# A change to a kernel

A Trainium2 kernel in raw Bass. Each change is traced through the code before it is run; then its result is given, and at the end why.

## The inputs

From the reference program:

~~~python
D_MODEL = 1024
BATCH = 1
SEQ = 256
DEPTH = 1
DEC_BATCH = 1
DEC_SEQ = 1024
PAST_LEN = 128
N_META = 16
RWKV_HEADS = 8
RWKV_HEAD_DIM = 64
RWKV_WIDTH = RWKV_HEADS * RWKV_HEAD_DIM
DIFF_HEADS = 4
DIFF_QK_DIM = 64
DIFF_V_DIM = 2 * DIFF_QK_DIM
DIFF_WIDTH = DIFF_HEADS * DIFF_V_DIM
MIX_WIDTH = RWKV_WIDTH + DIFF_WIDTH
DIFF_QK_WIDTH = DIFF_HEADS * 2 * DIFF_QK_DIM
IN_WIDTH = 3 * RWKV_WIDTH + 2 * DIFF_QK_WIDTH + DIFF_WIDTH
DECAY_LORA = 64
AAA_LORA = 64
GATE_LORA = 160
CONV_WIDTH = 3
ROPE_THETA = 500000.0
ROPE_DIMS = DIFF_QK_DIM // 4
D_FF = -(-8 * D_MODEL // (3 * 256)) * 256
Q_BLOCK = 128
NORM_EPS = 1e-6
GN_EPS = 64e-5
DECAY_SCALE = math.exp(-0.5)
kernel_name = "hymba_rwkv7_diffattn_encoder"
~~~

The reference program's inputs, by name, type and shape:

~~~text
x_prompt: float32 [1, 256, 1024]
x_sample: float32 [1, 1024, 1024]
meta_tokens: float32 [16, 1024]
ln1_g: float32 [1, 1024]
w_in: float32 [1, 1024, 3072]
conv_rkv: float32 [1, 3, 1536]
mix_w: float32 [1, 2, 1024]
mix_a: float32 [1, 2, 1024]
mix_g: float32 [1, 1024]
decay_w0: float32 [1, 2, 512]
decay_w1: float32 [1, 2, 1024, 64]
decay_w2: float32 [1, 2, 64, 512]
aaa_a0: float32 [1, 2, 512]
aaa_a1: float32 [1, 2, 1024, 64]
aaa_a2: float32 [1, 2, 64, 512]
gate_g1: float32 [1, 1024, 160]
gate_g2: float32 [1, 160, 512]
k_k: float32 [1, 512]
k_a: float32 [1, 512]
r_k: float32 [1, 8, 64]
lnx_g: float32 [1, 512]
lnx_b: float32 [1, 512]
q_norm_g: float32 [1, 64]
k_norm_g: float32 [1, 64]
diff_lambdas: float32 [1, 4, 64]
subln_g: float32 [1, 128]
w_out: float32 [1, 1024, 1024]
ln2_g: float32 [1, 1024]
w_gate: float32 [1, 1024, 2816]
w_up: float32 [1, 1024, 2816]
w_down: float32 [1, 2816, 1024]
~~~

## The kernel

This version passes the check below. Parts that the changes do not touch are left out, as marked.

~~~python
import math
from contextlib import ExitStack
import numpy as np
import concourse.bass as bass
from concourse import mybir
from concourse.alu_op_type import AluOpType as ALU
F32 = mybir.dt.float32
F32R = mybir.dt.float32r
ACT = mybir.ActivationFunctionType
AX_X = mybir.AxisListType.X
ds = bass.ds
P = 128
D = 1024
META = 16
LEN_A, LEN_B = META + 256, META + 1024
TOK = LEN_A + LEN_B
KT = D // P
# ... lines 18 to 22 left out
CH = 64
CH_A, CH_B = -(-LEN_A // CH), -(-LEN_B // CH)
CHUNKS = CH_A + CH_B
PAD_B = CH_A * CH
PTOK = CHUNKS * CH
TT = -(-TOK // P)
RW = 512
FT = RW // P
HEADS = 4
# ... lines 32 to 37 left out
BLK = 32
GS = 4
NG = -(-CHUNKS // GS)
UNITS = GS * 2 * FT
EACH = 2 * FT
# ... lines 43 to 47 left out
VRUNS = [(0, 2, P), (2, 3, LEN_A % P), (3, 11, P), (11, 12, LEN_B % P)]
PCOLS = {}
_at = 0
# ... lines 51 to 56 left out
def shape_constants():
# ... lines 58 to 74 left out
        before = s[:, None] < t[None, :] if d == 0 else s[:, None] > t[None, :]
# ... lines 76 to 80 left out
    swap = np.zeros((P, P), np.float32)
# ... lines 82 to 89 left out
    cos, sin = np.ones((P, TOK), np.float32), np.zeros((P, TOK), np.float32)
# ... lines 91 to 102 left out
SCOLS, _at = {}, 0
for _name, _a in SMALL.items():
    SCOLS[_name] = (_at, _a.shape[1])
    _at += _a.shape[1]
NSMALL = _at
SMALL_ARRAY = np.concatenate(list(SMALL.values()), axis=1)
SCRATCH_KIND = "Internal"
PRIMED = 2
AHEAD_M = 2
class Ctx(ExitStack):
    def __init__(self, nc, stage):
        super().__init__()
        self.nc, self.stage, self.sems = nc, stage, []
    def sb(self, name, shape, dtype=F32):
# ... lines 117 to 122 stand in the diff
    def lend(self, sems):
        self.sems = [own for own in self.sems if all(own is not sem for sem in sems)]
        return sems
    def reset(self):
        self.nc.clear_and_free_semaphores(self.sems)
        self.nc.all_engine_barrier()
        self.sems = []
    def prime(self, eng, done=()):
        done = dict(done)
        for i, sem in enumerate(self.sems):
            eng.sem_inc(sem, PRIMED + done.get(i, 0))
    def place(self, sem):
        return [i for i, own in enumerate(self.sems) if own is sem][0]
class Chain:
    def __init__(self, eng, sem, base=0):
        self.eng, self.sem, self.base, self.n = eng, sem, base, 0
    def __call__(self, ins):
        self.n += 1
        ins.then_inc(self.sem, 1)
        self.eng.wait_ge(self.sem, PRIMED + self.base + self.n)
# ... lines 143 to 148 left out
        last = nc.tensor.matmul(out[:, w * head.shape[1]:(w + 1) * head.shape[1]], squares[:, w * P:(w + 1) * P], head,
                                start=True, stop=True)
    return last
def spread(nc, out, values, ident, tokens):
    for w in range(-(-tokens // P)):
        tn = min(P, tokens - w * P)
        last = nc.tensor.matmul(out[:, w * P:w * P + tn], values[:, w * P:(w + 1) * P], ident[:, 0:tn],
                                start=True, stop=True)
# ... lines 157 to 164 left out
def norm_project(nc, g):
# ... lines 166 to 168 left out
    with Ctx(nc, "pj") as c:
        packed = [c.sb(f"packed{s}", (P, KT, P)) for s in range(2)]
        w = [[c.sb(f"w{s}{part}", (P, KT, P), F32R) for part in ("high", "rest")] for s in range(2)]
        raw = [c.sb(f"raw{s}", (P, TOK)) for s in range(2)]
        mixed = [c.sb(f"mixed{s}", (P, TOK)) for s in range(2)]
        own = g.early[:, 0:4 * D].rearrange("p (s d) -> p s d", d=D)
        ident = g.ident
        ss, mean, rms, rstd = (c.sb(n, (P, TT)) for n in ("ss", "mean", "rms", "rstd"))
# ... lines 177 to 186 left out
        scaled, turned, taken, high, rest = (c.sem(n) for n in ("scaled", "turned", "taken", "high", "rest"))
        looped = list(c.sems)
# ... lines 189 to 198 left out
        with nc.Block() as block:
            @block.sync
            def _(sp):
                def load_x(t):
                    if t >= len(places):
                        sp.wait_ge(turned, PRIMED + 2 * (t - len(places) + LENT + 1))
# ... lines 205 to 218 left out
                sp.dma_start(ident[:, :], g.small_of("ident")).then_inc(ident_in, 16)
# ... lines 220 to 237 left out
            def _(pe):
                def turn(t):
                    pe.wait_ge(scaled, PRIMED + t + 1)
                    for b in range(2):
                        if t:
                            pe.wait_ge(taken, PRIMED + 2 * t + b - 1)
                        for k in range(KT // 2):
                            at = (b * KT // 2 + k) * P
# ... lines 246 to 278 left out
            def _(act):
# ... lines 280 to 282 left out
                def root(t):
                    act.wait_ge(averaged, PRIMED + t + 1)
                    nc.scalar.activation(rms[:, t:t + 1], mean[:, t:t + 1], ACT.Sqrt).then_inc(rooted, 1)
# ... lines 286 to 288 left out
                def high_part(t):
                    act.wait_ge(taken, PRIMED + 2 * t + 2)
                    at = slice(t * P, (t + 1) * P)
# ... lines 292 to 322 left out
            def _(dve):
# ... lines 324 to 334 left out
                def remainder(t):
                    dve.wait_ge(high, PRIMED + t + 1)
                    at = slice(t * P, (t + 1) * P)
# ... lines 338 to 380 left out
def lora_in(nc, g):
    SLOTS = 12
# ... lines 383 to 386 left out
    with Ctx(nc, "lo") as c:
# ... lines 388 to 398 left out
        loaded, factors, edges, summed = c.sem("loaded"), c.sem("factors"), c.sem("edges"), c.sem("summed")
# ... lines 400 to 406 left out
        with nc.Block() as block:
# ... lines 408 to 440 left out
            def _(dve):
# ... lines 442 to 445 left out
                nc.vector.tensor_copy(near[:, :, LEN_A - 1:LEN_A + 1], x[:, :, LEN_A - 2:LEN_A + 2:3]).then_inc(edges, 1)
                nc.vector.tensor_copy(near[:, :, 0:TOK:TOK - 1], x[:, :, 1:TOK - 1:TOK - 3]).then_inc(edges, 1)
                dve.wait_ge(factors, 2)
                dve.wait_ge(edges, 2)
                for j, (turn, k, name, d) in enumerate(ITEMS):
# ... lines 451 to 456 left out
                    at = mixed[j % SLOTS][:, :]
# ... lines 458 to 467 left out
            def _(pe):
# ... lines 469 to 506 left out
                pe.wait_ge(loaded, 16)
# ... lines 508 to 515 left out
            def _(act):
# ... lines 517 to 525 left out
                def keep(turn, parts, kept=copied):
# ... lines 527 to 534 left out
                    last.then_inc(kept, 1)
# ... lines 536 to 550 left out
                    weigh(j)
                keep(1, both(0, acc))
# ... lines 553 to 558 stand in the diff
        r, k, v = [g.r_first, c.sb("r1", (P, PTOK))], [g.k_first, c.sb("k1", (P, PTOK))], slots("v")
        w2 = [g.w2_first, c.sb("w21", (P, 2, P))]
        heads, head_sum, ident, first, keep = g.heads, g.head_sum, g.ident, g.first_sb, g.keep_sb
# ... lines 562 to 566 left out
        tot = c.sb("tot", (P, 2, CHUNKS))
        st = c.sb("st", (P, 2, 2 * TT))
        sx = [c.sb(f"sx{d}", (P, CHUNKS, 4, CH)) for d in range(2)]
        psa, psb, psq = c.ps("psa", (P, 3 * 512)), c.ps("psb", (P, 3 * 512)), c.ps("psq")
        zeroed, fixed = c.sem("zeroed"), c.sem("fixed")
        kr_in, v_in = ([c.sem(f"{n}{s}") for s in range(2)] for n in ("kr_in", "v_in"))
        squared, sums, floored, rooted, inverted, rows, spreads, normed = (
            c.sem(n) for n in ("squared", "sums", "floored", "rooted", "inverted", "rows", "spreads", "normed"))
        w_prod, a_prod, sig_w, sig_a, affine = (c.sem(n) for n in ("w_prod", "a_prod", "sig_w", "sig_a", "affine"))
        scanned, mirrored, sums_read, exped, ready = (c.sem(n) for n in ("scanned", "mirrored", "sums_read", "exped", "ready"))
        kd_ready, av_ready, kd_added, kd_summed, bonus_prod, bonus = (
# ... lines 578 to 583 stand in the diff
        KR, V = 80, 32
        PARTS = (slice(0, CHUNKS // 2), slice(CHUNKS // 2, CHUNKS))
        def kr_loaded(eng, f):
            if f:
                eng.wait_ge(kr_in[f % 2], KR * ((f + 1) // 2))
        c.callback(c.reset)
        with nc.Block() as block:
            @block.sync
            def _(sp):
                def load_kr(f):
# ... lines 594 to 597 left out
                    for n, t in ((1, k), (0, r)):
                        for a, ln, p in SEQS:
                            row = (n * FT + f) * P
                            sp.dma_start(t[s][:, p:p + ln], g.proj[row:row + P, a:a + ln]).then_inc(kr_in[s], 16)
                def load_v(f):
                    s = f % 2
                    for a, ln, p in SEQS:
                        row = (2 * FT + f) * P
                        sp.dma_start(v[s][:, p:p + ln], g.proj[row:row + P, a:a + ln]).then_inc(v_in[s], 16)
                def store_bonus(f):
                    sp.wait_ge(bonus, f + 1)
                    sp.dma_start(g.bonus[f * P:(f + 1) * P, :], bon[:, :]).then_inc(bonus_stored, 16)
                sp.wait_ge(zeroed, 5)
# ... lines 611 to 616 stand in the diff
                        if f + 1 < FT:
                            load_v(f + 1)
                    for d in both:
                        if (f, d) != (FT - 1, 1):
                            sp.wait_ge(ready, 2 * f + d + 1)
                            sp.dma_start(g.sx[d, f], sx[d][:, :, :, :].rearrange("p c x t -> p (c x t)")).then_inc(sx_stored[d], 16)
# ... lines 623 to 625 left out
                for i, chunks in enumerate(PARTS):
                    sp.wait_ge(ready, 2 * FT + i)
# ... lines 628 to 633 stand in the diff
                nc.gpsimd.memset(chunked(ex[0])[:, :, 0:1], 1.0).then_inc(zeroed, 1)
                for t in (k[1], r[1], *v):
# ... lines 636 to 641 stand in the diff
                    for lo in range(0, PTOK, 512):
                        hi = min(lo + 512, PTOK)
                        last = nc.tensor.matmul(ps[:, lo:hi], lhsT, rhs[:, lo:hi], start=True, stop=True)
                    last.then_inc(sem, 1)
                def for_w(f, d):
# ... lines 647 to 649 left out
                    elif f >= 2:
# ... lines 651 to 663 left out
                def spread_norms(f):
# ... lines 665 to 668 left out
                    spread(nc, psa, q, ident, PTOK).then_inc(spreads, 1)
# ... lines 670 to 693 left out
            def _(act):
# ... lines 695 to 699 left out
                def root(f):
                    act.wait_ge(floored, f + 1)
                    nc.scalar.activation(st[:, 0, :], st[:, 0, :], ACT.Sqrt).then_inc(rooted, 1)
                def to_rows(f):
                    act.wait_ge(inverted, f + 1)
                    nc.scalar.copy(q[:, :].rearrange("p (a b) -> p a b", b=HD), by_rows(st[:, 1, :], 2)).then_inc(rows, 1)
# ... lines 706 to 770 left out
            def _(dve):
# ... lines 772 to 800 left out
                def last_operands(f):
                    tt(g.etot[:, 1, f, :], tot[:, 1, :], keep[:, 1, :], ALU.mult)
                    dve.wait_ge(av_ready, 2 * f + 2)
                    for chunks in PARTS:
                        o = lambda x: sx[1][:, chunks, SLOT[1][x], :]
                        of = lambda t: chunked(t)[:, chunks, :]
# ... lines 807 to 862 left out
HALVES = (slice(0, CH), slice(CH, P))
QUADS = tuple(slice(BLK * q, BLK * (q + 1)) for q in range(P // BLK))
QTOK = TOK // len(QUADS)
# ... lines 866 to 870 left out
def substitute(nc, pool, at, inv, tmp, chain):
    PAIR = 2
# ... lines 873 to 877 left out
    for lo in range(0, NG, PAIR):
        grp = slice(lo, lo + PAIR)
        for j in range(BLK - 1):
            rows, cols = BLK - 1 - j, j + 1
            shape = [P, PAIR, rows, cols]
# ... lines 883 to 887 left out
def chunks_and_mix(nc, g):
    LAST, FIRSTS = CHUNKS - 1, CHUNKS // 2
    TILES, PAIRS = FIRSTS, EACH // 2
# ... lines 891 to 902 left out
    with Ctx(nc, "ch") as c:
        masks, same, decay, ident = g.masks, g.same, g.decay, g.turner
# ... lines 905 to 909 left out
        kept = c.sb("kept", (P, EACH, CH))
# ... lines 911 to 914 left out
        two = lambda name: [c.sem(f"{name}{d}") for d in range(2)]
        zeroed = c.sem("zeroed")
        ops_in = [[[c.sem(f"ops_in{d}{x}{s}") for s in range(3)] for x in range(2)] for d in range(2)]
        v_in = [[c.sem(f"v_in{d}{s}") for s in range(3)] for d in range(2)]
# ... lines 919 to 931 left out
        scaled, turned, gated_y, done = c.sem("scaled"), c.sem("turned"), c.sem("gated_y"), c.sem("done")
# ... lines 933 to 939 left out
        CHAN, TOKS = HALVES, HALVES[::-1]
# ... lines 941 to 948 left out
        with nc.Block() as block:
# ... lines 950 to 959 left out
                def load_v(d, n):
                    if n >= 3:
                        sp.wait_ge(s_done[d], n - 2)
                    at = chunk_at(d, n) * FT * CH
                    sp.dma_start(vs[n % 3][TOKS[d], d, :, :].rearrange("p (x f) t -> p x (f t)", x=2),
                                 g.vt_dram[:, at:at + FT * CH].rearrange("(x t) w -> t x w", x=2)).then_inc(v_in[d][n % 3], 16)
# ... lines 966 to 1113 left out
            def _(pool):
# ... lines 1115 to 1157 left out
                for m in range(LATE):
                    pool.wait_ge(gated_y, m + 1)
                    pool.wait_ge(shifted, gates_of(m))
                    for x in range(2):
                        at = TILES - 1 - m + x * (2 * m + 1)
# ... lines 1163 to 1165 left out
            def _(act):
                copy = nc.scalar.copy
# ... lines 1168 to 1211 left out
                def root(b):
                    lo, hi = BATCHES[b]
                    act.wait_ge(floored, b + 1)
                    nc.scalar.activation(st[:, 1, lo:hi, :], st[:, 0, lo:hi, :], ACT.Sqrt).then_inc(rooted, 1)
# ... lines 1216 to 1233 left out
            def _(dve):
# ... lines 1235 to 1253 left out
                def add_y(d, n):
                    dve.wait_ge(s_done[d], n + 1)
                    dve.wait_ge(bst_copied[d], n + 1)
                    if n < FIRSTS:
                        if n >= 2:
                            dve.wait_ge(y_moved[d][n % 2], 16 * (n // 2))
                        to = y_row[n % 2][TOKS[d], :, :]
                    else:
                        to = g.y_last[TOKS[d], n - FIRSTS, :, :]
                    tt(flat(to), to_state[d][TOKS[d], :], flat(bst[d][n % 2][TOKS[d], :, :]), ALU.add).then_inc(y_added[d], 1)
# ... lines 1264 to 1298 left out
                def shift(i):
                    k, lo, hi = GATES[i]
                    dve.wait_ge(gates, i + 1)
                    at = g.bon[:, k, lo:hi]
                    nc.vector.scalar_tensor_tensor(out=at, in0=at, scalar=par("lnx_b", k), in1=gate[i % 4][:, 0:hi - lo],
                                                   op0=ALU.add, op1=ALU.mult).then_inc(shifted, 1)
                def with_gate(m):
                    dve.wait_ge(turned, m + 1)
# ... lines 1307 to 1335 left out
                for m in range(LATE, TILES):
                    dve.wait_ge(gated_y, m + 1)
                    at = two_chunks(m)
                    tt(z[:, :, at, :], z[:, :, at, :], bonus[:, :, at, :], ALU.add).then_inc(done_late, 1)
# ... lines 1340 to 1358 stand in the diff
        room = g.vt[:, :, :, :].rearrange("p h w t -> p (h w t)")
        WIDTH = 2 * FT * 2 * CH
        ab = [[room[:, (2 * s + d) * WIDTH:(2 * s + d + 1) * WIDTH].rearrange("p (n f x t) -> p n f x t", n=2, f=FT, t=CH)
               for d in range(2)] for s in range(SLOTS)]
        psn, banks = c.ps("psn", (P, 3 * 512)), c.ps("banks", (P, BANKS * 512))
# ... lines 1364 to 1371 stand in the diff
            [c.sem(f"{n}{s}") for s in range(2)] for n in ("loaded", "swp_in", "v_in", "below_stored", "v_stored"))
# ... lines 1373 to 1384 stand in the diff
            def _(sp):
                def load_raw(t):
                    if t >= 2:
                        sp.wait_ge(cosed, t - 1)
                        sp.wait_ge(squared, t - 1)
                    row = (3 * FT + t) * P
                    sp.dma_start(raw[t % 2][:, :], g.proj[row:row + P, :]).then_inc(loaded[t % 2], 16)
                def load_swapped(t):
# ... lines 1393 to 1395 left out
                    for lo in (0, HD):
                        for to, of in ((lo, lo + 8), (lo + 8, lo)):
                            sp.dma_start(swp[t % 2][to:to + 8, :], g.proj[row + of:row + of + 8, :]).then_inc(swp_in[t % 2], 16)
                def load_ab(m):
                    if m >= SLOTS:
                        sp.wait_ge(products, 2 * (m - SLOTS) + 2)
                    for n in (2 * m, 2 * m + 1):
                        for d in range(2):
                            lo = (chunk_at(d, n) * 4 + AB_AT) * CH
# ... lines 1405 to 1412 stand in the diff
                def store_below(grp):
                    sp.wait_ge(kept, last_of(grp))
                    for q in (1, 3):
                        sp.dma_start(g.below[q // 2, :, grp], below[grp % 2][QUADS[q], :, :].rearrange("p a b -> p (a b)")
                                     ).then_inc(below_stored[grp % 2], 16)
                def load_heads(h):
                    row = (5 * FT + h) * P
                    sp.dma_start(head_rows[h][:, 0:TOK], g.proj[row:row + P, :]).then_inc(heads_in[h], 16)
                def store_v(r):
                    sp.wait_ge(v_copied, r + 1)
# ... lines 1423 to 1438 stand in the diff
                m = SLOTS
                for t in range(TILES):
                    if t + 2 < TILES:
                        load_raw(t + 2)
# ... lines 1443 to 1445 left out
                        m += 1
# ... lines 1447 to 1456 stand in the diff
                        sp.wait_ge(squared, t + 1)
                        load_heads(2 * i)
                        sp.wait_ge(sums, t + 1)
# ... lines 1460 to 1468 stand in the diff
                                  for sem in sems]
            @block.gpsimd
            def _(pool):
# ... lines 1472 to 1480 stand in the diff
                    pe.wait_ge(squared, t + 1)
                    if t:
                        pe.wait_ge(meaned, t)
                    for q, quad in enumerate(QUADS):
                        last = nc.tensor.matmul(psq[quad, 0:QTOK], mean[:, :], sq[t % 2][:, q * QTOK:(q + 1) * QTOK], start=True, stop=True)
# ... lines 1486 to 1491 stand in the diff
                        q = lo // QTOK
                        last = nc.tensor.matmul(psn[:, lo:hi], heads[:, q * P:(q + 1) * P], rows[t % 2][:, lo - q * QTOK:hi - q * QTOK],
                                                start=True, stop=True)
                    last.then_inc(spreads, 1)
                def part(n):
                    m, x = n // 2, n % 2
                    pe.wait_ge(ab_in[m % SLOTS], 64 * (m // SLOTS + 1))
                    if n >= BANKS:
                        pe.wait_ge(kept, n - BANKS + 1)
                    bank = banks[:, n % BANKS * 512:(n % BANKS + 1) * 512]
                    for u in range(2 * FT):
                        for d in range(2):
                            left, right = (ab[m % SLOTS][d][HALVES[x], u // FT, u % FT, i, :] for i in range(2))
                            last = nc.tensor.matmul(bank[HALVES[d], u * CH:(u + 1) * CH], left, right, start=True, stop=True)
# ... lines 1506 to 1519 stand in the diff
                        at, f = q // FT * CH, q % FT
# ... lines 1521 to 1529 stand in the diff
                    part(3 * t + 1)
                    sum_up(t + 1)
# ... lines 1532 to 1549 stand in the diff
                def root(t):
                    act.wait_ge(inverted, t + 1)
                    if t >= 2:
                        act.wait_ge(spreads, t - 1)
                    nc.scalar.activation(rows[t % 2][:, :], st[t % 2][:, :], ACT.Sqrt).then_inc(rooted, 1)
                def keep(n):
                    grp = n // GS
                    act.wait_ge(products, n + 1)
                    if n % GS == 0 and grp >= 2:
                        act.wait_ge(turned, grp - 1)
                        act.wait_ge(below_stored[grp % 2], 32 * (grp // 2))
                    got = banks[:, n % BANKS * 512:(n % BANKS + 1) * 512].rearrange("p (u t) -> p u t", t=CH)
                    to = slice(n % GS * 2 * FT, (n % GS + 1) * 2 * FT)
                    for q, quad in enumerate(QUADS):
                        lo = q % 2 * BLK
                        nc.scalar.copy(diag[grp % 2][quad, to, :], got[quad, :, lo:lo + BLK])
                    for q in (1, 3):
                        last = nc.scalar.copy(below[grp % 2][QUADS[q], to, :], got[QUADS[q], :, 0:BLK])
                    last.then_inc(kept, 1)
                def keep_v(r):
                    lo, hi, _at, _n = RANGES[r]
                    act.wait_ge(v_turned, r + 1)
                    if r >= 2:
                        act.wait_ge(v_stored[r % 2], 16 * (r // 2))
# ... lines 1574 to 1581 stand in the diff
                    if t + 2 < TILES:
                        square(t + 2)
# ... lines 1584 to 1591 stand in the diff
                    dve.wait_ge(sums, t + 1)
                    if t >= 2:
                        dve.wait_ge(rooted, t - 1)
                    nc.vector.tensor_scalar(st[t % 2][:, :], psq[:, 0:QTOK], 1e-6, None, ALU.add).then_inc(meaned, 1)
                    dve.wait_ge(meaned, t + 1)
                    nc.vector.reciprocal(st[t % 2][:, :], st[t % 2][:, :]).then_inc(inverted, 1)
                def with_sin(t):
                    dve.wait_ge(swp_in[t % 2], 64 * (t // 2 + 1))
# ... lines 1600 to 1606 stand in the diff
                    dve.wait_ge(cosed, t + 1)
                    nc.vector.tensor_tensor(rot[t % 2][:, :], nrm[:, :], rot[t % 2][:, :], ALU.add).then_inc(added, 1)
                def scaled(t):
                    dve.wait_ge(added, t + 1)
                    dve.wait_ge(spreads, t + 1)
                    out, scale = (g.qr[:, t, :], HD ** -0.5) if t < HEADS else (g.kr[:, t - HEADS, :], 1.0)
                    nc.vector.scalar_tensor_tensor(out=out, in0=rot[t % 2][:, :], scalar=scale, in1=psn[:, 0:TOK],
                                                   op0=ALU.mult, op1=ALU.mult).then_inc(roped, 1)
# ... lines 1615 to 1630 stand in the diff
                for t in range(TILES):
                    scaled(t)
                    if t + 1 < TILES:
                        with_sin(t + 1)
                        inverse(t + 1)
# ... lines 1636 to 1643 stand in the diff
    for a, ln, _p in SEQS:
        pieces = -(-ln // P)
# ... lines 1646 to 1649 left out
    units = [(h,) + u for h in range(HEADS) for u in units]
    ALL = len(units)
    with Ctx(nc, "at") as c:
        ident = c.sb("ident", (P, P))
        pr = [[c.sb(f"pr{s}{x}", (P, LEN_B)) for x in range(2)] for s in range(2)]
        amT = [c.sb(f"amT{s}", (P, 9, P)) for s in range(2)]
        st = [c.sb(f"st{s}", (P, 2, 4)) for s in range(2)]
# ... lines 1657 to 1663 stand in the diff
        ident_in, lam_in, chain, lamb = c.sem("ident_in"), c.sem("lam_in"), c.sem("chain"), c.sem("lamb")
        two = lambda name: [c.sem(f"{name}0"), c.sem(f"{name}1")]
        scores, maxed, exped = two("scores"), two("maxed"), two("exped")
        diffed, outs, ocopied = c.sem("diffed"), c.sem("outs"), c.sem("ocopied")
        turned, act_copied, tail_copied = c.sem("turned"), c.sem("act_copied"), c.sem("tail_copied")
        tiles_of = [[range(0, 4), range(4, 7), range(7, 9)] if u[3] == LEN_B else [range(0, 3)] for u in units]
# ... lines 1670 to 1676 left out
        def copied(eng, k, b):
            if b == 0:
                eng.wait_ge(act_copied, PRIMED + act0[k] + 1)
            else:
                eng.wait_ge(tail_copied, PRIMED + dve0[k] + AFTER[b])
# ... lines 1682 to 1694 left out
        with nc.Block() as block:
            @block.sync
            def _(sp):
                c.prime(sp)
                sp.dma_start(ident[:, :], g.small_of("ident")).then_inc(ident_in, 16)
                sp.dma_start(lam[:, :], g.lambdas.partition_broadcast(P)).then_inc(lam_in, 16)
                sp.wait_ge(solved, PRIMED + 1)
                sp.dma_start(g.inverses, inverses[:, :, :, :].rearrange("p a i j -> p (a i j)")).then_inc(solved, 16)
# ... lines 1703 to 1709 left out
            def _(pe):
# ... lines 1711 to 1722 left out
                def turn(k, b):
# ... lines 1724 to 1731 left out
                    last.then_inc(turned, 1)
# ... lines 1733 to 1757 left out
            def _(act):
# ... lines 1759 to 1763 left out
                def turn_copy(k, b):
                    act.wait_ge(turned, PRIMED + bat0[k] + b + 1)
                    if b == 0:
                        act.wait_ge(outs, PRIMED + k - 1)
                    copy_batch(nc.scalar.copy, k, b).then_inc(act_copied, 1)
                def out_of(k):
                    act.wait_ge(outs, PRIMED + k + 1)
                    nc.scalar.copy(g.o_rows[:, units[k][0], k % NU, :], pO[:, out_cols(k)]).then_inc(ocopied, 1)
# ... lines 1772 to 1826 left out
def attention_out_and_solve_out(nc, g):
    NU = OUT_TILES
    with Ctx(nc, "as") as c:
# ... lines 1830 to 1836 left out
        ident, sg = c.sb("ident", (P, P)), c.sb("sg", (P, 1))
# ... lines 1838 to 1846 left out
        squared, summed, floored, inverted, rooted, scaled, turned, kept = (
# ... lines 1848 to 1853 left out
        with nc.Block() as block:
# ... lines 1855 to 1924 left out
            def _(pe):
# ... lines 1926 to 1937 left out
                def second(grp):
# ... lines 1939 to 1942 left out
                    for u in range(len(steps_of(grp)) * 2 * FT):
                        for d in range(2):
                            q = QUADS[2 * d]
                            one, two = by_row[q, grp, u, :], half[grp % 2][q, u, :]
# ... lines 1947 to 1971 left out
                def root():
                    act.wait_ge(inverted, 1)
                    nc.scalar.activation(st[:, 2, :, :], st[:, 1, :, :], ACT.Sqrt).then_inc(rooted, 1)
# ... lines 1975 to 2008 left out
def out_project(nc, g):
    with Ctx(nc, "op") as c:
        w_high, w_low = (c.sb(n, (P, KT, D), F32R) for n in ("w_high", "w_low"))
        m_high, m_low = ([c.sb(f"{n}{s}", (P, KT, P), F32R) for s in range(2)] for n in ("m_high", "m_low"))
        ident = c.sb("ident", (P, P))
# ... lines 2014 to 2024 left out
        CW = HALF // 2
# ... lines 2026 to 2042 left out
        loaded = [c.sem(f"loaded{s}") for s in range(2)]
        products = [c.sem(f"products{s}") for s in range(2)]
        added, squared, rooted, scaled = c.sem("added"), c.sem("squared"), c.sem("rooted"), c.sem("scaled")
        chain = [c.sem(f"chain{s}") for s in range(2)]
        turned, taken = c.sem("turned"), c.sem("taken")
# ... lines 2048 to 2051 left out
        with nc.Block() as block:
# ... lines 2053 to 2234 left out
            def _(dve):
# ... lines 2236 to 2296 left out
                def hidden(m):
                    rest_up(m + 1, 0)
                    dve.wait_ge(f_silued, PRIMED + m + 1)
                    for n in range(2):
                        dve.wait_ge(f_upped, PRIMED + 2 * m + n + 1)
                        at = cut(g.ff_gate, n * CW, CW)
                        done = nc.vector.tensor_tensor(at, f_up_ps[m][:, n, 0:CW], at, ALU.mult)
# ... lines 2304 to 2314 left out
def ffn(nc, g):
    CW = HALF // 2
# ... lines 2317 to 2319 left out
    with Ctx(nc, "ff") as c:
        hh, hl = (c.sb(n, (P, FFT, HALF), F32R) for n in ("hh", "hl"))
        raw = [cut(g.ff_raw, s * D, D) for s in range(2)]
# ... lines 2323 to 2330 left out
        loaded, cut_high, cut_low, used = (by_slot(n) for n in ("loaded", "cut_high", "cut_low", "used"))
# ... lines 2332 to 2334 left out
        rows = [c.sem(f"rows{t}") for t in range(SPLIT)]
# ... lines 2336 to 2342 left out
        with nc.Block() as block:
            @block.sync
            def _(sp):
                ahead = [(loaded[y], 16 * AHEAD_M + 16) for y in range(2)] + [(sem[y], AHEAD_M + 1) for sem in (cut_high, cut_low) for y in range(2)]
# ... lines 2347 to 2489 left out
            def _(dve):
# ... lines 2491 to 2494 left out
                def tile(half, m, s):
                    rest(0, turn_of(half, m) + 1)
                    dve.wait_ge(silued, PRIMED + half * FFT + m + 1)
                    for n in range(2):
                        dve.wait_ge(upped, PRIMED + 2 * (half * FFT + m) + n + 1)
                        done = nc.vector.tensor_tensor(gate[:, n * CW:(n + 1) * CW], up_ps[s][n][:, 0:CW],
# ... lines 2501 to 2535 left out
class Tensors:
# ... lines 2537 to 2550 left out
        self.cos = dram["cos"]
        self.sin = dram["sin"]
        self.first = dram["first"]
        self.keep = dram["keep"]
    def small_of(self, name):
        lo, wd = SCOLS[name]
        return self.small[:, lo:lo + wd]
def encoder(nc, g):
    scratch = lambda name, shape: nc.dram_tensor(f"dram_{name}", list(shape), F32, kind=SCRATCH_KIND).ap()
    g.proj = scratch("proj", (3072, TOK))
# ... lines 2561 to 2564 left out
    g.inverses = scratch("inverses", (P, NG * BLK * BLK))
# ... lines 2566 to 2569 left out
    with Ctx(nc, "all") as whole:
        g.par_sb = whole.sb("par", (P, NPAR))
        with Ctx(nc, "mixer") as mixer:
            g.etot = mixer.sb("etot", (P, 2, FT, CHUNKS))
            with Ctx(nc, "lora") as lora:
                g.hid = lora.sb("hid", (P, 2, PTOK))
                g.early = lora.sb("early", (P, 3 * PTOK + 4 * P + 2 + 2 * CHUNKS))
# ... lines 2577 to 2579 left out
                g.heads, g.ident, g.head_sum = small[:, 2 * P:3 * P], small[:, 3 * P:4 * P], small[:, 4 * P:4 * P + 2]
                g.keep_sb = small[:, 4 * P + 2:].rearrange("p (d c) -> p d c", d=2)
                with Ctx(nc, "n") as norm:
                    g.nT = norm.sb("nT", (P, KT, TT * P))
                    with Ctx(nc, "parts") as parts:
# ... lines 2585 to 2590 stand in the diff
                room = g.y_first[:, :, :, :].rearrange("p m e t -> p (m e t)")
                g.rot_room = [room[:, n * TOK:(n + 1) * TOK] for n in range(2)]
                g.o_rows = room[:, 0:HEADS * OUT_TILES * P].rearrange("p (h u t) -> p h u t", h=HEADS, t=P)
                with Ctx(nc, "solve") as solve:
                    g.at = solve.sb("at", (P, NG, BLK, BLK))
                    with Ctx(nc, "heads") as kept:
# ... lines 2597 to 2602 stand in the diff
                    g.y_square = rows.sb("y_square", (P, CHUNKS // 2, EACH))
                    g.est = rows.sb("est", (P, NG, UNITS, CH))
                    g.masks, g.same = rows.sb("masks", (P, 4 * CH)), rows.sb("same", (P, CH))
                    g.decay, g.turner = rows.sb("decay", (P, EACH, CHUNKS)), rows.sb("turner", (P, P))
# ... lines 2607 to 2610 left out
                    g.w2 = room[:, after + 2 * PTOK:after + 2 * PTOK + 2 * RW].rearrange("p (h t) -> p h t", t=RW)
# ... lines 2612 to 2627 left out
    rows = [column(a["ln1_g"][0]), column(a["ln2_g"][0])]
# ... lines 2629 to 2666 left out
~~~

## The check

Each version is built for the chip and then run in the instruction-level simulator with its race detector on. The run must end, and the outputs must be finite and agree with the reference within bounds. A version can fail by a data race, a semaphore race, a deadlock, NaN or inf, wrong values, a read of memory that it has not written, or a refusal by the build. The simulator fills memory that was never written with NaN and refuses most reads of bytes that still belong to an earlier tile. The race detector takes semaphore waits and drains, with what follows from them, as order. Queue order serves between TensorE's matmuls and transposes, except in the row-tile case below; on another engine it does not order a compute instruction's write after an earlier compute instruction's read, whatever the distance. It also counts as data races, when nothing orders them, two engines on one PSUM bank and 32-partition quadrant, reads included; two matmuls from different row tiles of one tiling mode into one bank and quadrant; and two Pool instructions in which different Q7 cores both read or both write the same 16 partitions, the cores being counted from each operand's start partition. A wait on an engine's compute instruction covers its earlier compute instructions. Most reads of SBUF or PSUM bytes last written under another tensor's name are refused, padding included.

## Change 1, to the kernel above

~~~diff
--- before.py
+++ after.py
@@ -117,6 +117,8 @@
         return self.enter_context(self.nc.sbuf_tensor(f"{self.stage}_{name}", list(shape), dtype))
     def ps(self, name, shape=(P, 512)):
         return self.enter_context(self.nc.psum_tensor(f"{self.stage}_{name}", list(shape), F32))
+    def far(self, name, shape):
+        return self.enter_context(self.nc.sbuf_tensor(f"{self.stage}_{name}", list(shape), F32, side="right"))
     def sem(self, name):
         self.sems.append(self.nc.alloc_semaphore(name=f"{self.stage}_{name}"))
         return self.sems[-1]
@@ -553,6 +555,7 @@
                 for j in range(ENDS[1] + SLOTS, ENDS[2]):
                     weigh(j)
                 keep(2, both(1, acc2)[0:1])
+RANGES = ((0, CH_A, 0, LEN_A), (17, CHUNKS, LEN_A + 12 * CH, LEN_B - 12 * CH), (CH_A, 11, LEN_A, 6 * CH), (11, 17, LEN_A + 6 * CH, 6 * CH))
 def prep(nc, g):
     with Ctx(nc, "pr") as c:
         slots = lambda name: [c.sb(f"{name}{s}", (P, PTOK)) for s in range(2)]
@@ -578,6 +581,7 @@
             c.sem(n) for n in ("kd_ready", "av_ready", "kd_added", "kd_summed", "bonus_prod", "bonus"))
         sx_stored = [c.sem(f"sx_stored{d}") for d in range(2)]
         bonus_stored, a_made = c.sem("bonus_stored"), c.sem("a_made")
+        ahead_in, v_zeroed = c.sem("ahead_in"), c.sem("v_zeroed")
         par = lambda name, off: cut(g.par_sb, PCOLS[name] + off, 1)
         chunked = lambda t: t[:, :].rearrange("p (c t) -> p c t", t=CH)
         both = (0, 1)
@@ -611,6 +615,13 @@
                 load_kr(1)
                 load_v(0)
                 load_v(1)
+                for to, of in ((g.raw_first, g.proj[3 * FT * P:(3 * FT + 1) * P, :]), (g.cos_sb, g.cos), (g.sin_sb, g.sin),
+                               *((t, g.small_of(name)) for name, t in g.ahead_small.items())):
+                    sp.dma_start(to[:, :], of).then_inc(ahead_in, 16)
+                for rows_at in range(2):
+                    _lo, _hi, at, n = RANGES[rows_at]
+                    sp.dma_start(g.v_rows[rows_at][:, :, 0:n], g.proj[2 * RW:3 * RW, at:at + n].rearrange("(f p) t -> p f t", p=P)
+                                 ).then_inc(ahead_in, 16)
                 for f in range(FT):
                     if f >= 1:
                         store_bonus(f - 1)
@@ -628,6 +639,8 @@
                     sp.dma_start(g.sx[1, FT - 1, :, 4 * CH * chunks.start:4 * CH * chunks.stop],
                                  sx[1][:, chunks, :, :].rearrange("p c x t -> p (c x t)")).then_inc(sx_stored[1], 16)
                 g.sx_stored, g.bonus_stored = c.lend(sx_stored), c.lend([bonus_stored])[0]
+                g.ahead_in, g.v_zeroed = c.lend([ahead_in, v_zeroed])
+                g.ahead_loads = 16 * (3 + len(g.ahead_small) + 2)
                 g.sx_stores, g.bonus_stores = (16 * FT, 16 * (FT + len(PARTS) - 1)), 16 * FT
             @block.gpsimd
             def _(pool):
@@ -636,6 +649,9 @@
                     for a, ln, p in SEQS:
                         last = nc.gpsimd.memset(t[:, p + ln:PAD_B if p == 0 else PTOK], 0.0)
                     last.then_inc(zeroed, 1)
+                for rows_at in range(2):
+                    lo, hi, _at, n = RANGES[rows_at]
+                    nc.gpsimd.memset(g.v_rows[rows_at][:, :, n:(hi - lo) * CH], 0.0).then_inc(v_zeroed, 1)
             @block.tensor
             def _(pe):
                 def product(ps, lhsT, rhs, sem):
@@ -1340,19 +1356,17 @@
 def solve_and_attention_in(nc, g):
     TILES, BANKS, SLOTS = 2 * HEADS, 3, 3
     PAIRS_N = CHUNKS // 2
-    RANGES = ((0, CH_A, 0, LEN_A), (17, CHUNKS, LEN_A + 12 * CH, LEN_B - 12 * CH), (CH_A, 11, LEN_A, 6 * CH), (11, 17, LEN_A + 6 * CH, 6 * CH))
     with Ctx(nc, "sa") as c:
         two = lambda name, n=TOK: [c.sb(f"{name}{s}", (P, n)) for s in range(2)]
-        raw, sq0 = two("raw"), c.sb("sq0", (P, TOK))
-        mean, heads = c.sb("mean", (P, BLK)), c.sb("heads", (P, len(QUADS) * P))
-        swap, ident, centre = c.sb("swap", (P, P)), c.sb("ident", (P, P)), c.sb("centre", (P, CH))
+        raw, sq0 = [g.raw_first, c.sb("raw1", (P, TOK))], c.sb("sq0", (P, TOK))
+        heads = c.sb("heads", (P, len(QUADS) * P))
+        mean, ident, swap, centre = (g.ahead_small[n] for n in ("quarter_mean", "ident", "swap", "centre"))
         swapped = c.sb("swapped", (P, 2))
         st = [c.sb(f"st{s}", (P, QTOK)) for s in range(2)]
+        rows = [c.sb(f"rows{s}", (P, QTOK)) for s in range(2)]
+        vt = [c.sb(f"vt{s}", (P, 6 * FT, CH)) for s in range(2)]
         swp, nrm, rot = two("swp"), c.sb("nrm", (P, TOK)), g.rot_room
-        rows = [c.sb(f"rows{s}", (P, QTOK)) for s in range(2)]
-        cos, sin = c.sb("cos", (P, TOK)), c.sb("sin", (P, TOK))
-        v = [c.sb(f"v{s}", (P, FT, 6 * CH)) for s in range(2)]
-        vt = [c.sb(f"vt{s}", (P, 6 * FT, CH)) for s in range(2)]
+        cos, sin, v = g.cos_sb, g.sin_sb, g.v_rows
         sq = [sq0, c.sb("sq1", (P, TOK))]
         diag = [c.sb(f"diag{s}", (P, UNITS, BLK)) for s in range(2)]
         below = [c.sb(f"below{s}", (P, UNITS, BLK)) for s in range(2)]
@@ -1364,8 +1378,8 @@
         psq, psg = c.ps("psq"), c.ps("psg")
         squared, sums, meaned, rooted, inverted, spreads, roped = (
             c.sem(n) for n in ("squared", "sums", "meaned", "rooted", "inverted", "spreads", "roped"))
-        small_in, wide_in, blanked, swap_made, swap_kept = (
-            c.sem(n) for n in ("small_in", "wide_in", "blanked", "swap_made", "swap_kept"))
+        small_in, blanked, swap_made, swap_kept = (
+            c.sem(n) for n in ("small_in", "blanked", "swap_made", "swap_kept"))
         sined, cosed, added = (c.sem(n) for n in ("sined", "cosed", "added"))
         heads_turned, heads_copied, v_turned, v_copied = (c.sem(n) for n in ("heads_turned", "heads_copied", "v_turned", "v_copied"))
         loaded, swp_in, v_in, below_stored, v_stored = (
@@ -1373,12 +1387,20 @@
         ab_in = [c.sem(f"ab_in{s}") for s in range(SLOTS)]
         heads_in = [c.sem(f"heads_in{h}") for h in range(HEADS)]
         head_rows = (raw[0], sq[0], raw[1], sq[1])
-        v_zeroed, products, kept, turned = (c.sem(n) for n in ("v_zeroed", "products", "kept", "turned"))
+        products, kept, turned = (c.sem(n) for n in ("products", "kept", "turned"))
+        heads_by_act = c.sem("heads_by_act")
         last_of = lambda grp: min((grp + 1) * GS, CHUNKS)
         turned_in = lambda t: [grp for grp in range(NG) if 3 * t - 2 < last_of(grp) - 1 <= 3 * t + 1]
         gamma = lambda t: cut(g.par_sb, PCOLS[("q_norm_g", "k_norm_g")[t // HEADS]], 1)
-        c.sems += [*g.sx_stored, g.bonus_stored]
+        c.sems += [*g.sx_stored, g.bonus_stored, g.ahead_in, g.v_zeroed]
         sx_done = lambda eng: [eng.wait_ge(g.sx_stored[d], g.sx_stores[d]) for d in range(2)]
+        DVE_HEADS, ACT_HEADS = (0, 1, 3), (2,)
+        head_bank = lambda h: banks if h in ACT_HEADS else psn
+        def keep_heads(copy, eng, h):
+            eng.wait_ge(heads_turned, h + 1)
+            for w0, w1, n in VRUNS:
+                last = copy(g.vt[0:n, h, w0:w1, :].rearrange("p w t -> p (w t)"), head_bank(h)[0:n, w0 * P:w1 * P])
+            return last
         c.callback(c.reset)
         with nc.Block() as block:
             @block.sync
@@ -1405,8 +1427,7 @@
                             sp.dma_start(ab[m % SLOTS][d][:, n % 2, :, :, :].rearrange("p f x t -> p f (x t)"),
                                          g.sx[d, :, :, lo:lo + 2 * CH].rearrange("f p x -> p f x")).then_inc(ab_in[m % SLOTS], 16)
                 def load_v(r):
-                    if r >= 2:
-                        sp.wait_ge(v_turned, r - 1)
+                    sp.wait_ge(v_turned, r - 1)
                     _lo, _hi, at, n = RANGES[r]
                     sp.dma_start(v[r % 2][:, :, 0:n], g.proj[2 * RW:3 * RW, at:at + n].rearrange("(f p) t -> p f t", p=P)
                                  ).then_inc(v_in[r % 2], 16)
@@ -1423,16 +1444,12 @@
                     lo, hi, _at, _n = RANGES[r]
                     sp.dma_start(g.vt_dram[:, lo * FT * CH:hi * FT * CH], vt[r % 2][:, 0:(hi - lo) * FT, :].rearrange("p a b -> p (a b)")
                                  ).then_inc(v_stored[r % 2], 16)
-                load_raw(0)
-                for t, name in ((mean, "quarter_mean"), (heads, "quarter_heads"), (ident, "ident"), (swap, "swap"), (centre, "centre")):
-                    sp.dma_start(t[:, :], g.small_of(name)).then_inc(small_in, 16)
+                sp.dma_start(heads[:, :], g.small_of("quarter_heads")).then_inc(small_in, 16)
                 load_raw(1)
                 sx_done(sp)
                 load_ab(0)
                 sp.wait_ge(blanked, 2)
                 load_swapped(0)
-                sp.dma_start(sin[:, :], g.sin).then_inc(wide_in, 16)
-                sp.dma_start(cos[:, :], g.cos).then_inc(wide_in, 16)
                 load_ab(1)
                 load_swapped(1)
                 load_ab(2)
@@ -1447,10 +1464,9 @@
                     if t:
                         for grp in turned_in(t - 1):
                             store_below(grp)
-                    if t == 1:
-                        sp.wait_ge(v_zeroed, 2)
-                        load_v(0)
-                        load_v(1)
+                    if t < 2:
+                        load_v(t + 2)
+                        store_v(t)
                     if t >= TILES - 2:
                         i = t - (TILES - 2)
                         sp.wait_ge(cosed, t + 1)
@@ -1460,9 +1476,6 @@
                         load_heads(2 * i + 1)
                 for grp in turned_in(TILES - 1):
                     store_below(grp)
-                for r in (2, 3):
-                    load_v(r)
-                    store_v(r - 2)
                 store_v(2)
                 store_v(3)
                 g.solve_stored = [(sem, n) for sems, n in ((c.lend(below_stored), 32 * (NG // 2)), (c.lend(v_stored), 16 * (len(RANGES) // 2)))
@@ -1472,9 +1485,6 @@
                 sx_done(pool)
                 for s in range(2):
                     nc.gpsimd.memset(swp[s][:, :], 0.0).then_inc(blanked, 1)
-                for r in range(2):
-                    lo, hi, _at, n = RANGES[r]
-                    nc.gpsimd.memset(v[r][:, :, n:(hi - lo) * CH], 0.0).then_inc(v_zeroed, 1)
             @block.tensor
             def _(pe):
                 def sum_up(t):
@@ -1486,6 +1496,8 @@
                     last.then_inc(sums, 1)
                 def spread_roots(t):
                     pe.wait_ge(rooted, t + 1)
+                    if t == 0:
+                        pe.wait_ge(small_in, 16)
                     if t:
                         pe.wait_ge(roped, t)
                     for lo, hi in zip(BANK_CUTS, BANK_CUTS[1:]):
@@ -1506,14 +1518,17 @@
                     last.then_inc(products, 1)
                 def turn_heads(h):
                     pe.wait_ge(heads_in[h], 16)
-                    if h:
-                        pe.wait_ge(heads_copied, h)
+                    if h in ACT_HEADS:
+                        pe.wait_ge(v_copied, len(RANGES))
+                    elif h:
+                        pe.wait_ge(heads_copied, DVE_HEADS.index(h))
                     for w, (t0, tn) in enumerate(VTILES):
-                        last = nc.tensor.transpose(psn[0:tn, w * P:(w + 1) * P], head_rows[h][:, t0:t0 + tn], ident[:, :])
+                        last = nc.tensor.transpose(head_bank(h)[0:tn, w * P:(w + 1) * P], head_rows[h][:, t0:t0 + tn], ident[:, :])
                     last.then_inc(heads_turned, 1)
                 def turn_v(r):
                     lo, hi, _at, _n = RANGES[r]
-                    pe.wait_ge(v_in[r % 2], 16 * (r // 2 + 1))
+                    if r >= 2:
+                        pe.wait_ge(v_in[r % 2], 16)
                     if r:
                         pe.wait_ge(v_copied, r)
                     for q in range((hi - lo) * FT):
@@ -1521,9 +1536,13 @@
                         for h in HALVES:
                             last = nc.tensor.matmul(banks[h, q * CH:(q + 1) * CH], v[r % 2][h, f, at:at + CH], centre[h, :], start=True, stop=True)
                     last.then_inc(v_turned, 1)
-                pe.wait_ge(small_in, 80)
+                pe.wait_ge(g.ahead_in, g.ahead_loads)
                 nc.tensor.matmul(psg[:, 0:2], swap[:, :], cut(g.par_sb, PCOLS["q_norm_g"], 2), start=True, stop=True).then_inc(swap_made, 1)
+                pe.wait_ge(g.v_zeroed, 2)
+                turn_v(0)
                 sum_up(0)
+                turn_v(1)
+                pe.wait_ge(v_copied, 2)
                 part(0)
                 for t in range(TILES - 1):
                     spread_roots(t)
@@ -1532,18 +1551,20 @@
                     part(3 * t + 2)
                     part(3 * t + 3)
                 spread_roots(TILES - 1)
-                pe.wait_ge(v_zeroed, 2)
                 pe.wait_ge(kept, CHUNKS)
-                turn_v(0)
+                turn_v(2)
                 pe.wait_ge(roped, TILES)
                 turn_heads(0)
-                for j in range(1, HEADS):
-                    turn_v(j)
-                    turn_heads(j)
+                turn_v(3)
+                for h in range(1, HEADS):
+                    turn_heads(h)
             @block.scalar
             def _(act):
                 def square(t):
-                    act.wait_ge(loaded[t % 2], 16 * (t // 2 + 1))
+                    if t:
+                        act.wait_ge(loaded[t % 2], 16 * ((t + 1) // 2))
+                    else:
+                        act.wait_ge(g.ahead_in, g.ahead_loads)
                     if t >= 2:
                         act.wait_ge(sums, t - 1)
                     nc.scalar.activation(sq[t % 2][:, 0:TOK], raw[t % 2][:, :], ACT.Square).then_inc(squared, 1)
@@ -1574,8 +1595,11 @@
                     n = (hi - lo) * FT
                     nc.scalar.copy(vt[r % 2][:, 0:n, :].rearrange("p a b -> p (a b)"), banks[:, 0:n * CH]).then_inc(v_copied, 1)
                 square(0)
+                act.wait_ge(g.sx_stored[0], g.sx_stores[0])
+                keep_v(0)
+                keep_v(1)
+                root(0)
                 square(1)
-                root(0)
                 keep(0)
                 for t in range(TILES - 1):
                     keep(3 * t + 1)
@@ -1584,8 +1608,10 @@
                     root(t + 1)
                     keep(3 * t + 2)
                     keep(3 * t + 3)
-                for r in range(len(RANGES)):
+                for r in (2, 3):
                     keep_v(r)
+                for h in ACT_HEADS:
+                    keep_heads(nc.scalar.copy, act, h).then_inc(heads_by_act, 1)
             @block.vector
             def _(dve):
                 def inverse(t):
@@ -1600,7 +1626,8 @@
                     nc.vector.scalar_tensor_tensor(out=rot[t % 2][:, :], in0=swp[t % 2][:, :], scalar=cut(swapped, t // HEADS, 1),
                                                    in1=sin[:, :], op0=ALU.mult, op1=ALU.mult).then_inc(sined, 1)
                 def with_cos(t):
-                    dve.wait_ge(loaded[t % 2], 16 * (t // 2 + 1))
+                    if t:
+                        dve.wait_ge(loaded[t % 2], 16 * ((t + 1) // 2))
                     nc.vector.scalar_tensor_tensor(out=nrm[:, :], in0=raw[t % 2][:, :], scalar=gamma(t),
                                                    in1=cos[:, :], op0=ALU.mult, op1=ALU.mult).then_inc(cosed, 1)
                     dve.wait_ge(sined, t + 1)
@@ -1615,16 +1642,11 @@
                 def turn_diag(grp):
                     dve.wait_ge(kept, last_of(grp))
                     nc.vector.transpose(g.at[:, grp, :, :], diag[grp % 2][:, :, :].rearrange("p u c -> p c u")).then_inc(turned, 1)
-                def keep_heads(h):
-                    dve.wait_ge(heads_turned, h + 1)
-                    for w0, w1, n in VRUNS:
-                        last = nc.vector.tensor_copy(g.vt[0:n, h, w0:w1, :].rearrange("p w t -> p (w t)"), psn[0:n, w0 * P:w1 * P])
-                    last.then_inc(heads_copied, 1)
                 dve.wait_ge(swap_made, 1)
                 nc.vector.tensor_copy(swapped[:, :], psg[:, 0:2]).then_inc(swap_kept, 1)
                 dve.wait_ge(swap_kept, 1)
                 inverse(0)
-                dve.wait_ge(wide_in, 32)
+                dve.wait_ge(g.ahead_in, g.ahead_loads)
                 with_sin(0)
                 with_cos(0)
                 dve.wait_ge(g.bonus_stored, g.bonus_stores)
@@ -1636,8 +1658,8 @@
                         with_cos(t + 1)
                     for grp in turned_in(t):
                         turn_diag(grp)
-                for h in range(HEADS):
-                    keep_heads(h)
+                for h in DVE_HEADS:
+                    keep_heads(nc.vector.tensor_copy, dve, h).then_inc(heads_copied, 1)
 def attention(nc, g):
     units = []
     v0 = 0
@@ -1657,7 +1679,7 @@
         lam = c.sb("lam", (P, 4 * HD))
         lams = c.sb("lams", (P, 4))
         solve_tmp = c.sb("solve_tmp", (P, 2, BLK * BLK // 4))
-        inverses = c.sb("inverses", (P, NG, BLK, BLK))
+        inverses = c.far("inverses", (P, NG, BLK, BLK))
         solve_chain, solved = c.sem("solve_chain"), c.sem("solved")
         pS = [c.ps(f"pS{x}", (P, 3 * 512)) for x in range(2)]
         pT, pO = c.ps("pT"), c.ps("pO")
@@ -2585,6 +2607,10 @@
                         g.nh, g.nl = (parts.sb(n, (P, KT, TT * P), F32R) for n in ("nh", "nl"))
                         norm_project(nc, g)
                     lora_in(nc, g)
+                ahead = Ctx(nc, "ahead")
+                g.raw_first, g.cos_sb, g.sin_sb = (ahead.far(n, (P, TOK)) for n in ("raw", "cos", "sin"))
+                g.v_rows = [ahead.far(f"v{s}", (P, FT, 6 * CH)) for s in range(2)]
+                g.ahead_small = {n: ahead.far(n, (P, SCOLS[n][1])) for n in ("quarter_mean", "ident", "swap", "centre")}
                 prep(nc, g)
             with Ctx(nc, "first") as first:
                 g.y_first, g.z0 = first.sb("y_first", (P, CHUNKS // 2, EACH, CH)), first.sb("z0", (P, HEADS, OUT_TILES))
@@ -2597,6 +2623,7 @@
                         g.qr, g.kr = kept.sb("qr", (P, HEADS, TOK)), kept.sb("kr", (P, HEADS, TOK))
                         g.vt = kept.sb("vt", (P, HEADS, len(VTILES), P))
                         solve_and_attention_in(nc, g)
+                        ahead.close()
                         attention(nc, g)
                 with Ctx(nc, "rows") as rows:
                     g.y_last = rows.sb("y_last", (P, CHUNKS // 2, EACH, CH))
~~~

### Trace

1. The hunks, in order.
- `far` allocates SBUF with side="right". `RANGES` moves to module level.
- `prep` gains the semaphores `ahead_in` and `v_zeroed`, nine SP loads, two Pool memsets, and a lend of both.
- `solve_and_attention_in` takes raw[0], cos, sin, v, mean, ident, swap and centre from `g`. `rows` and `vt` move ahead of `swp`. `wide_in` goes, and `small_in` now counts one load.
- V ranges 0 and 1 are turned first on PE. SP issues load_v(2), load_v(3), store_v(0) and store_v(1) at t = 0, 1.
- Head 2 goes to `banks` and is copied by ACT with `heads_by_act`.
- `inverses` in `attention` goes right. The `ahead` context opens before `prep` and closes before `attention`.

2. Count of `ahead_in`. There are three wide loads, four small ones and two V loads, so 9 x 16 = 144. `g.ahead_loads = 16 * (3 + len(g.ahead_small) + 2)` gives 144. PE, ACT and DVE wait for the full total, so no partial count of overlapping DMAs can pass. `v_zeroed` rises to 2 and PE waits for 2.

3. Does the reset of `prep` clear these while DMAs are in flight? `lend` removes both from `c.sems`, and `reset` clears only what stays. The next stage adds them with `c.sems += [*g.sx_stored, g.bonus_stored, g.ahead_in, g.v_zeroed]`. Its waits precede its own reset.

4. Who writes the V bytes? RANGES[0] = (0, 5, 0, 272) and RANGES[1] = (17, 22, 1040, 272). The loads fill columns 0:272 and the memsets fill 272:320, under the same tensor names and on disjoint bytes. turn_v(0) reads 5 x 64 = 320 columns of each f, all written. Ranges 2 and 3 fill all 384 columns. Their reload follows `sp.wait_ge(v_turned, r - 1)`, 1 for r = 2 and 2 for r = 3, so the WAR is ordered. `v_in[r % 2]` reaches 16 once and PE waits for 16.

5. Raw loads. raw[0] first comes through `ahead_in`; raw(1) gives loaded[1] = 16; raw(2) gives loaded[0] = 16; raw(3) gives loaded[1] = 32. The new wait `16 * ((t + 1) // 2)` yields 16, 16, 32, 32 for t = 1, 2, 3, 4, and 64 for t = 7, whose fourth load is on loaded[1]. `with_cos(0)` has no own wait, but DVE has already executed `dve.wait_ge(g.ahead_in, g.ahead_loads)`. sin and cos are covered by the same line.

6. `heads` alone is on `small_in`. Its first reader is spread_roots(0), which waits for 16. sum_up(0) reads mean and turn_v reads centre, both after the 144 wait. The transposes read ident after it too.

7. PE and ACT start, checked for a cycle. PE: turn_v(0), sum_up(0), turn_v(1), wait v_copied 2, part(0). ACT: square(0), wait sx_stored[0], keep_v(0), keep_v(1), root(0), square(1), keep(0). sum_up(0) needs square(0), which is first on ACT. turn_v(1) needs v_copied 1, from keep_v(0). root(0) needs inverted 1, from sums 1, already issued on PE. The sx stores were issued in the previous stage. Nothing closes a cycle here.

8. SP at t = 0: load_v(2) needs v_turned 1, and store_v(0) needs v_copied 1. Both come before part(0), so SP cannot starve PE of ab loads through them. At t = 1 the values are 2 and 2, equally early. At the end ACT's keep_v(2) waits v_stored[0] = 16 and keep_v(3) waits v_stored[1] = 16, both issued by then. `store_v(2)` and `store_v(3)` bring each to 32, matching the lent 32.

9. PSUM banks. turn_v(0) writes 20 x 64 = 1280 columns of `banks`; ACT reads them, and turn_v(1) waits v_copied 1. part(0) follows v_copied 2, so keep_v(1)'s reads do not meet its writes. turn_v(2) follows kept 22 and v_copied 2. turn_v(3) waits v_copied 3. The two halves of each turn_v matmul use row tiles h with output partitions h, hence different quadrants. The check counts two row tiles only in one bank and quadrant.

10. Head transposes. turn_heads(0) follows roped 8, so DVE has finished with psn. turn_heads(1) waits heads_copied 1. turn_heads(2) writes `banks` after v_copied 4. turn_heads(3) returns to psn with `DVE_HEADS.index(3)` = 2, which is head 1's copy. ACT reads only `banks` and DVE only psn, so the two may copy at once. 12 x 128 = 1536 columns fit three banks. Head 2's ACT write into g.vt, whose bytes held `ab`, follows heads_turned 3 and thereby all part matmuls.

11. `heads_by_act` has no waiter. Its increment ends with the block, as head 3's last `heads_copied` increment does, and no later wait reads either number. ACT's Block end stands between it and the clear.

12. Space in the solve stage, in floats: 176 + 5632 + 40 + 6144 + 10496 + 6144 = 28632 as base, then raw1 and sq0 2624, heads 512, swapped 2, st 656, rows 656, vt 3072, swp 2624, nrm 1312, sq1 1312, diag 2048, below 2048, reaching 45498. The right side holds 3936 + 3072 + 352 = 7360. Together that is 52858, or 211432 bytes, plus `par`, against about 208 KiB.

13. Space in `prep`: the printed tensors come to 25014 floats, and 7360 are added. Lines 562 to 566 are left out, so the total cannot be formed. Room for about 20800 hidden floats remains, near fourteen PTOK buffers. This stays open.

14. Do the moved `rows` and `vt` meet stores still reading `sx` or `bon`? vt lies at about 33086 to 36158 floats. ACT writes it after `act.wait_ge(g.sx_stored[0], g.sx_stores[0])`, and rows after the same wait. sx[1] sits 5632 floats above sx[0]; it would touch vt only if sx[0] began below 30526. If sx[0] began between 25624 and 30526, it would also lie under raw and sq0, which the passing code writes before any sx wait. A meeting with sx[1] is still only taken as unlikely, since its place depends on the omitted lines too. The place of `bon` is in the omitted lines.
raw1 and heads are loaded before `sx_done`, but they end below the highest range that the old version loaded unguarded.

15. Lifetime of `ahead`. It stays open through both stages, and closes after the solve stage's reset and barrier, before `inverses` takes the right side. Its loads overwrite bytes of the norm tensors only after the lora stage has reset. The `inverses` store's final wait is in omitted lines.

16. Weighing. Semaphore counts, PSUM hand-overs and the first trips all close. The open points are the hidden size of `prep` and the place of `bon` under vt. The riskiest new access is ACT's early write of vt over bytes of the stored sx, closed by the wait on `g.sx_stored[0]`. The forecast is a pass, with a refusal for space or a race on vt as the remaining risks.

Verdict before the run: it passes the check (chance of passing: 68 in 100).

### Result

The version failed with a data race.

~~~text
RaceCondition: Single-core race (core 0)
WRITE(at_st0) without proper synchronization with prior op READ(sa_vt1) that updates sa_v_stored1 to 32, but this WRITE only waited on sa_v_stored1 >= 16 since its last clear or decrement (20 increments before that are not counted). The prior op is SDMA packets on HWDGE queue of SP (qSPDynamicHW) engines 0,1,2,3,4,5,6,7,8,9,10,11,12,13,14,15 (#225 on engine 0).
Prior Instruction I-2336 :  SP DMACopy wait:S[sa_v_copied]>=4 out=[dt.float32@dram_vt_set+2816:[[5632, 128], [1, 1536]]] in=[dt.float32@sa_vt1_set:[[1536, 128], [1, 1536]]] queue=qSPDynamicHW mode=Copy oob_is_err=True cce_op=AluOpType.bypass single_packet=False ant_dge_precooked=True  update:S[sa_v_stored1]+=16
Current Instruction I-5408 : DVE TensorReduce wait:S[at_scores0]>=3 out=[dt.float32@at_st0_set:[[8, 128], [1, 1]]] in=[dt.float32@at_pS0_set:[[1536, 128], [1, 272]]] op=AluOpType.max axis=AxisListType.X negate=True  update:S[at_maxed0]++1
~~~

## Trying a fix

The write is DVE's first maximum into `at_st0`; it knows only `sa_v_stored1` >= 16, from `keep_v(3)`. The unfinished read is `store_v(3)`, which brings the count to 32. That semaphore is lent, and neither `reset` nor its barrier waits for the DMA. Counted from the common base in floats, `st0` starts at 128 + 4160 + 2304 = 6592. With `vt` moved ahead of `swp`, `vt1` spans about 5986 to 7522 (formerly about 17282 to 18818). `vt0`, from about 4450, likewise meets `amT`; `lam` and `solve_tmp` meet `vt1`. So all writers in `attention` need both V stores complete. One SP wait before the block ends serves every engine through the barrier and keeps the moved layout. `below` moved down too, so its lent stores are waited for in the same loop.

~~~diff
--- before.py
+++ after.py
@@ -1481,4 +1481,6 @@
                 g.solve_stored = [(sem, n) for sems, n in ((c.lend(below_stored), 32 * (NG // 2)), (c.lend(v_stored), 16 * (len(RANGES) // 2)))
                                   for sem in sems]
+                for sem, n in g.solve_stored:
+                    sp.wait_ge(sem, n)
             @block.gpsimd
             def _(pool):
~~~

SP reaches the barrier only with each `v_stored` at 32 and each `below_stored` at 96, so every write in `attention` follows those reads. The totals are reachable: two V stores of 16, and three groups of two `below` stores of 16, per semaphore. Before the barrier no engine waits for SP after them, so no cycle arises, and no space is added. The remaining risk is a later race over the right-hand `inverses` or another moved buffer, whose waits are left out. Chance of passing: 82 in 100.

The patched version passed the check.

The run confirms that the reported race is gone and that no other fault follows in the check; the patched version was not run on a chip. The patch cures the fault with more order than needed. "all writers in `attention`" is false: `ident` and `pr` end at 4288, below `vt0`. `below`, at 14818 to 16866, meets no printed tensor of `attention`, whose left-side tensors end at 7380, so the need for its wait is not shown; lines 1670 to 1676 are left out. Lost is the stores' overlap with `attention`; waits before its overlapping writes would also serve.

## Why change 1 failed

The deciding rule is on the DMA page of the Trainium skill: only the full completion count shows that a DMA has finished. Before the change `vt` began near 15746, above 13524, where the printed tensors of `attention` ended, so its bytes were disjoint from theirs and needed no wait. A chip is exposed too, since a late read would store attention's values in `g.vt_dram` (not run).

The trace in hindsight. Step 8 ended at "bring each to 32, matching the lent 32". It checked the count and never asked which bytes those lent stores still read when the stage closes. Step 14 asked only about earlier stores under the new `vt`, the opposite direction. Step 15 considered only `ahead` and `inverses` for reuse.

The numbers were already on the page. Step 12's base of 28632 and step 14's vt range of about 33086 to 36158 put vt1 at about 34622 to 36158. The printed start of `attention` (`ident`, `pr`, `amT`, `st`) puts st0 at 28632+6592 = 35224, inside it.

Step 16 named `vt` as the riskiest access but closed it with `g.sx_stored[0]`, a wait that orders only the previous stage's stores. The other half of the lifetime, after `c.lend(v_stored)`, had no closing line before `attention`; the patched version supplies one.

To carry over. When a change moves a buffer whose last DMA completes on a semaphore lent to a later stage, lay over its new address the tensors of each stage that runs before that count is waited for, and require either disjoint bytes or that something, such as a wait for the full lent count, orders the first write to shared bytes after that DMA.
